# A change to a kernel

A Trainium2 kernel in raw Bass. Each change is traced through the code before it is run; then its result is given, and at the end why.

## The inputs

From the reference program:

~~~python
D_MODEL = 1024
BATCH = 1
SEQ = 256
DEPTH = 2
N_MIXERS = 2
D_FF = 4 * D_MODEL
NORM_EPS = 1e-6
GLA_HEADS = 4
GLA_DK = D_MODEL // 2 // GLA_HEADS
GLA_DV = D_MODEL // GLA_HEADS
GLA_GATE_RANK = 16
GLA_TAU = 16.0
GLA_CHUNK = 64
GLA_IN = 2 * GLA_HEADS * GLA_DK + 2 * D_MODEL + GLA_GATE_RANK
DIFF_HEADS = 8
DIFF_DH = D_MODEL // DIFF_HEADS // 2
DIFF_DV = 2 * DIFF_DH
DIFF_IN = 3 * D_MODEL
ROPE_THETA = 500000.0
ROPE_DIM = DIFF_DH // 4
Q_BLOCK = 128
N_GLA = (DEPTH + 1) // 2
N_DIFF = DEPTH // 2
EPS = 1e-6
BLOCK = 128
RET_HEADS = D_MODEL // 256
RET_DK = 256
RET_DV = 2 * RET_DK
RET_QK = RET_HEADS * RET_DK
RET_V = RET_HEADS * RET_DV
RET_IN = 2 * RET_QK + 2 * RET_V
ROPE_BASE = 10000.0
SB_HEADS = D_MODEL // 64
SB_DH = 64
SB_IN = 3 * SB_HEADS * SB_DH
D_FF_2 = 2816
CONV_W = 3
_drawn_inputs = setup_inputs
def setup_inputs(seed=0):
    out = dict(first_inputs(seed))
    for name, value in second_inputs(seed + 1).items():
        if name != "x":
            out[name + "_2"] = value
    return out
def setup_inputs(seed=0):
    import zlib
    import numpy as np
    out = dict(_drawn_inputs(seed))
    spreads = {}
    factors = {'gla_b_a': 3.28,
     'gla_b_r': 8.0,
     'gla_norm_g': 3.488,
     'diff_subln_g': 3.161,
     'sb_norm_2': 5.107,
     'ffn_norm_2': 3.095,
     'ffn_conv_b_2': 3.135,
     'final_norm_2': 2.82}
    for name, (base, spread) in spreads.items():
        noise = np.random.default_rng([zlib.crc32(name.encode()), seed]).standard_normal(out[name].shape)
        drawn = base * np.exp(spread * noise) if base else spread * noise
        out[name] = __import__('jax').numpy.asarray(drawn.astype(out[name].dtype))
    for name, factor in factors.items():
        out[name] = (out[name] * factor).astype(out[name].dtype)
    return out
~~~

## The kernel

This version passes the check below. Parts that the changes do not touch are left out, as marked.

~~~python
import math
import numpy as np
import concourse.bass as bass
from concourse import mybir
from contextlib import ExitStack
P = 128
T = 256
TT = T // P
D = 1024
KT = D // P
DEPTH = 2
F_MLP = 4 * D
# ... lines 13 to 15 left out
DH_, DDH, DDV = 8, 64, 128
ROPE_DIM, ROPE_THETA = 16, 500000.0
RH_, RDK, RDV = 4, 256, 512
SH_, SDH = 16, 64
# ... lines 20 to 22 left out
NSLOT = 4
CHUNK = 2048
# ... lines 25 to 29 left out
UNITS = F_MLP // 256
ADA_IN_MLP = {u: (2, 3, 3)[(u - 1) % 3] for u in range(1, 13)}
GROUPS = FT // 2
C_GV, C_GQ, C_GK, C_GR, C_GO = 0, 4, 6, 8, 12
C_M0 = 16
C_DQ = C_M0 + 2 * UNITS
C_DK, C_DV, C_DO = C_DQ + 4, C_DQ + 8, C_DQ + 12
C_M1 = C_DQ + 16
C_RQ = C_M1 + 2 * UNITS
C_RK, C_RV, C_RG, C_RO = C_RQ + 4, C_RQ + 8, C_RQ + 16, C_RQ + 24
C_F0 = C_RQ + 32
# ... lines 41 to 73 left out
        self.sem, self.n = sem, 0
# ... lines 75 to 78 left out
def build(nc, x_d, pos_d, stream_d, ada_d, cols_d, shp_d, retc_d, wa_d, wa2_d, br_d, gng_d, lam_d, sub_d,
# ... lines 80 to 85 left out
    with ctx:
        def sb(name, shape, dt=f32):
            return ctx.enter_context(nc.sbuf_tensor(name, shape, dt))
        def sem(name):
            return ctx.enter_context(nc.semaphore(name))
        raw = sb("raw", [P, NSLOT, CHUNK])
        w_hi = sb("w_hi", [P, NSLOT, CHUNK], f32r)
        w_lo = sb("w_lo", [P, NSLOT, CHUNK], f32r)
        x = sb("x", [P, TT, D])
        h_hi = sb("h_hi", [P, KT, T], f32r)
        h_lo = sb("h_lo", [P, KT, T], f32r)
        row = sb("row", [P, D])
        acc = sb("acc", [P, D])
        ada_offset = nc.sbuf_base
        ada = sb("ada", [P, ADA_RING, D])
        cols = sb("cols", [P, NCOL])
        shp = sb("shp", [P, NSHP])
        mod = sb("mod", [P, ADA_PARTS * KT])
        gsc = sb("gsc", [P, 4 * KT])
        csil = sb("csil", [P, KT])
        maskr = sb("maskr", [P, 5 * P], f32r)
        gng = sb("gng", [P, GDV])
        sub = sb("sub", [P, DDV])
        lamc = sb("lamc", [P, 4])
        rope = sb("rope", [P, 2, TT, ROPE_DIM // 2])
        posi = sb("posi", [P, TT], i32)
        ssq = sb("ssq", [P, 16])
        rstd = sb("rstd", [P, 16])
        el = sb("el", [P, GH_ * 4])
        stat = sb("stat", [P, 2, 16])
        arena_offset = nc.sbuf_base
        arena = sb("arena", [P, 12 * 1024])
        A0 = arena_offset
        def at(name, word, shape, dt=f32):
            return nc.alloc_sbuf_tensor_at(name, [P, *shape], dt, offset=A0 + 4 * word)
# ... lines 121 to 154 left out
        d_q = at("d_q", 0, [TT, D])
        d_k = at("d_k", 2048, [TT, D])
        d_v = at("d_v", 4096, [TT, D])
        d_qt = at("d_qt", 6144, [KT, T])
        d_kt = at("d_kt", 8192, [KT, T])
        d_rt = at("d_rt", 10240, [4, TT, 16, 8])
# ... lines 161 to 166 stand in the diff
        ang = at("ang", 10752, [4, TT, 8])
        r_q = at("r_q", 0, [KT, T])
        r_k = at("r_k", 2048, [KT, T])
        r_v = at("r_v", 4096, [TT, RH_ * RDV])
        r_g = at("r_g", 8192, [TT, RH_ * RDV])
        y_hi = at("y_hi", 0, [KT, T], f32r)
# ... lines 173 to 184 left out
        ps = ctx.enter_context(nc.psum_tensor("ps", [P, 8, 512], f32))
        ident = shp[:, S_ID:S_ID + P]
        raw_in = [sem(f"raw_in{i}") for i in range(NSLOT)]
        hi_done = [sem(f"hi_done{i}") for i in range(NSLOT)]
        lo_done = [sem(f"lo_done{i}") for i in range(NSLOT)]
        used = [sem(f"used{i}") for i in range(NSLOT)]
        ada_in = [sem(f"ada_in{i}") for i in range(ADA_RING)]
        early_in = [sem(f"early_in{i}") for i in range(2 * NSLOT)]
# ... lines 193 to 212 left out
        y_part = sem("y_part")
# ... lines 214 to 220 left out
        y_act = sem("y_act")
# ... lines 222 to 261 left out
        rope_k = sem("rope_k")
        dtr = sem("dtr")
        dtr_act = sem("dtr_act")
        ds_mm = sem("ds_mm")
        ds_max = sem("ds_max")
        ds_exp = sem("ds_exp")
# ... lines 268 to 273 stand in the diff
        rs_mm = sem("rs_mm")
        rsm_done = sem("rsm_done")
        ro_mm = sem("ro_mm")
        rsq = sem("rsq")
        rrs = sem("rrs")
        ry = sem("ry")
# ... lines 280 to 292 left out
        xf_done = sem("xf_done")
        lam_exp = sem("lam_exp")
        gsc_done = sem("gsc_done")
        wal_done = sem("wal_done")
        fin_done = sem("fin_done")
        sq_done = sem("sq_done")
# ... lines 299 to 313 stand in the diff
                return y_act, 4 * BY_ACT.index(y) + bank + 1
            return y_dve, 4 * BY_DVE.index(y) + bank + 1
        def y_written(y, bank):
            return (y_part, 3 * y + bank + 1) if bank < 3 else multiplied(Y_LAST[y])
        def split_of(stage, t, b):
            return HL_BASE[stage] + 4 * t + b + 1
# ... lines 320 to 323 left out
        def early_slot(s):
            r = s - ADA_RING
            if 0 <= r < 2 * NSLOT:
                return raw[:, r // 2, (r % 2) * D:(r % 2 + 1) * D], early_in[r], 16
            return ada[:, s % ADA_RING, :], ada_in[s % ADA_RING], 16 if s < ADA_RING else 32
        def slot_visit(c):
            return c if isinstance(c, tuple) else (c % NSLOT, c // NSLOT)
        def multiplied(c):
            s, v = slot_visit(c)
            return used[s], v + 1
# ... lines 334 to 341 left out
        STORED = list(range(NCHUNK))
        for c0 in (C_M0, C_M1):
# ... lines 344 to 350 left out
                STORED[ffn_chunk(c0, g, 2)] = c0 + min(3 * g + 4, 3 * GROUPS - 1)
        assert sorted(STORED) == list(range(NCHUNK))
        def tile_1(h):
            return h[:, 0:4, P:T]
        def four(a):
# ... lines 356 to 361 stand in the diff
            k = ap.shape[1]
            return ap.rearrange("p (o k) -> p o k", o=1).to_broadcast([P, n, k])
        @block.sync
        def _(sp):
            sp.dma_start(cols[:, :], cols_d).then_inc(cols_in, 16)
            for s in range(2 * KT):
                part, k = s % 2, s // 2
                if s >= ADA_RING + 2 * NSLOT:
                    if part:
                        sp.wait_ge(ada_pe, (s - 2 * NSLOT - ADA_RING) // 2 + 1)
                    else:
                        sp.wait_ge(ada_step, s - 2 * NSLOT - ADA_RING + 2)
# ... lines 374 to 377 left out
                first = (part * KT + k) * P
                place, landed, _ = early_slot(s)
                sp.dma_start(place, ada_d[first:first + P, :]).then_inc(landed, 16)
            for c in range(NSLOT):
# ... lines 382 to 384 left out
            for c in range(NSLOT, NCHUNK):
                s, v = slot_visit(c)
                first = STORED[c] * P
                sp.wait_ge(lo_done[s], v)
                sp.dma_start(raw[:, s, :], stream_d[first:first + P, :]).then_inc(raw_in[s], 16)
# ... lines 390 to 394 left out
        def _(pool):
# ... lines 396 to 422 left out
            pool.wait_ge(*y_read(Y_GR, 3))
            gate_bias(0)
            for h in range(GH_):
                pool.wait_ge(gsq_done, 2 * h + 2)
                inverse_rms(stat[:, 1, 2 * h:2 * h + 2], stat[:, 0, 2 * h:2 * h + 2], 2, GDV).then_inc(grs_done, 1)
# ... lines 428 to 434 left out
            for h in range(DH_):
                pool.wait_ge(do_act, h + 1)
                inverse_rms(stat[:, 1, 2 * h:2 * h + 2], stat[:, 0, 2 * h:2 * h + 2], 2, DDV).then_inc(drs, 1)
# ... lines 438 to 452 left out
            for h in range(RH_):
                pool.wait_ge(rsq, 2 * h + 2)
                inverse_rms(stat[:, 1, 2 * h:2 * h + 2], stat[:, 0, 2 * h:2 * h + 2], 2, RDV).then_inc(rrs, 1)
# ... lines 456 to 458 left out
        def _(act):
            ac = Count(act_chain)
            def hi(c):
# ... lines 462 to 467 left out
                act.activation(w_hi[:, s, :], raw[:, s, :], ACT.Copy).then_inc(hi_done[s], 1)
            def square(x_count, n, dst=sq_out):
                t, half = n // 2, n % 2
                if x_count:
                    act.wait_ge(x_done, x_count - 3 + n)
                part = slice(half * 512, (half + 1) * 512)
                act.activation(dst[:, t, part], x[:, t, part], ACT.Square, scale=D ** -0.5,
                               accum_out=ssq[:, 2 * half + t:2 * half + t + 1]).then_inc(ssq_done, 1)
            def square_scaled(n):
                t, half = n // 2, n % 2
                act.wait_ge(xf_done, n + 1)
                part = slice(half * 512, (half + 1) * 512)
                act.activation(sq_fg[t][:, half, :], xn[:, t, part], ACT.Square, scale=D ** -0.5,
                               accum_out=ssq[:, 6 + 2 * half + t:7 + 2 * half + t]).then_inc(ssq_done, 1)
            def norm_tile(stage, t, scale_col, bias_col):
                for b in range(4):
                    if b % 2 == 0:
                        act.wait_ge(tr_done, 4 * stage + 2 * t + b // 2 + 1)
                    for kt in (2 * b, 2 * b + 1):
                        src = ps[:, 4 + 2 * t + kt // 4, (kt % 4) * P:(kt % 4 + 1) * P]
                        last = act.activation(h32[:, kt, t * P:(t + 1) * P], src, ACT.Identity,
                                              bias=bias_col(kt) if bias_col else 0.0, scale=scale_col(kt))
# ... lines 490 to 494 left out
            def boundary(k, x_count, stage, scale_col, bias_col, c0, first=None, func=ACT.Copy):
# ... lines 496 to 515 left out
                if first is not None:
                    evacuate(first, 2, multiplied(c0), func)
                    evacuate(first, 3, multiplied(c0 + 1), func)
            def norm_rows(stage, scale_col, bias_col):
                for b in range(4):
                    act.wait_ge(tr_done, 4 * stage + b + 1)
                    for j in range(2):
                        kt = 2 * b + j
                        last = act.activation(h32[:, kt, :], ps[:, 4 + b, j * T:(j + 1) * T], ACT.Identity,
                                              bias=bias_col(kt) if bias_col else 0.0, scale=scale_col(kt))
                    if b == 3:
                        ac.inc(last)
                        act.wait_ge(act_chain, ac.n)
                        last = act.activation(h_hi[:, 2 * b:2 * b + 2, :], h32[:, 2 * b:2 * b + 2, :], ACT.Copy)
                    last.then_inc(hh_done, 1)
            def split_stage(stage, dst):
                for b in range(4):
                    act.wait_ge(tr_done, 4 * stage + b + 1)
                    act.activation(dst[:, 2 * b:2 * b + 2, :].rearrange("p k t -> p (k t)"), ps[:, 4 + b, :],
                                   ACT.Copy).then_inc(hh_done, 1)
            def read_y(y, dst, scale=1.0, func=ACT.Copy):
                for b in range(4):
                    act.wait_ge(*y_written(y, b))
                    act.activation(dst[:, b // 2, (b % 2) * 512:(b % 2 + 1) * 512], ps[:, b, :], func, scale=scale)\
                        .then_inc(y_act, 1)
            def gate_row():
                act.wait_ge(gate_mm, 1)
                for j in range(2):
                    last = act.activation(row[:, j * 512:(j + 1) * 512], ps[:, 6 + j, :], ACT.Copy, scale=-1.0)
# ... lines 545 to 551 left out
            act.activation(g_wah[:, :], g_wa[:, :], ACT.Copy).then_inc(wah_done, 1)
# ... lines 553 to 557 left out
            act.activation(lamc[:, 2:4], lamc[:, 0:2], ACT.Exp).then_inc(lam_exp, 1)
            act.activation(maskr[:, 0:P], ident, ACT.Copy)
            act.activation(maskr[:, P:4 * P], shp[:, S_CAUS:S_CAUS + 3 * P], ACT.Copy)
            act.activation(maskr[:, 4 * P:5 * P], shp[:, S_SBM:S_SBM + P], ACT.Copy).then_inc(mask_done, 1)
            act.wait_ge(ada_pe, KT)
            for j in range(2):
                act.activation(srow[0:1, j * 512:(j + 1) * 512], ps[0:1, 2 + j, :], ACT.Copy).then_inc(srow_done, 1)
# ... lines 565 to 567 left out
            for c in range(1, NSLOT):
                hi(c)
            act.wait_ge(abs_done, 1)
            ac.inc(act.activation(g_t[:, :, :], g_t[:, :, :], ACT.Exp, scale=-1.0))
# ... lines 572 to 576 left out
            act.activation(g_eb[:, :, :], g_b[:, :, :], ACT.Exp, scale=1.0 / GTAU)
            act.activation(g_en[:, :, :], g_b[:, :, :], ACT.Exp, scale=-1.0 / GTAU)
            act.activation(el[:, :], g_b[:, :, :].rearrange("p h (c j) -> p (h c) j", j=GCH)[:, :, GCH - 1],
                           ACT.Exp, scale=1.0 / GTAU)
            act.activation(g_es[:, :, :], g_t[:, :, :], ACT.Exp, scale=1.0 / GTAU).then_inc(eb_done, 1)
            hi(C_GV + 6)
            read_y(Y_GV, g_v)
            for c in range(C_GV + 3, C_GR + 2):
                hi(c + 4)
            for b in range(2):
                act.wait_ge(kt_mm, b + 1)
                act.activation(g_kst[:, 2 * b:2 * b + 2, :, :].rearrange("p h t k -> p (h t k)"), ps[:, 6 + b, :],
                               ACT.Copy).then_inc(kst_done, 1)
            for c in range(C_GR + 2, C_GO):
                hi(c + 4)
            for b in range(4):
                act.wait_ge(*y_read(Y_GR, b))
                g = g_r[:, b // 2, (b % 2) * 512:(b % 2 + 1) * 512]
                act.activation(g, g, ACT.Silu).then_inc(silu_done, 1)
            for h in range(GH_):
                act.wait_ge(go_mm, h + 1)
                for t in range(TT):
                    k = 2 * h + t
                    act.activation(h_hi[:, k, :], ps[:, h, t * GDV:(t + 1) * GDV], ACT.Square,
                                   accum_out=stat[:, 0, k:k + 1]).then_inc(gsq_done, 1)
            split_stage(TR_GO, h_hi)
            hi(C_M0)
            act.wait_ge(gsc_done, 2)
            boundary(1, X_GLA, TR_N1, lambda kt: gsc[:, KT + kt:KT + kt + 1],
                     lambda kt: mod[:, SH_C * KT + kt:SH_C * KT + kt + 1], C_M0, 0, ACT.Relu)
            def mlp(layer, c0):
                B = UNITS * layer
                for u in range(UNITS):
                    par = u % 2
                    act.wait_ge(*((fc_tr, 2 * layer + u + 1) if u < 2 else multiplied(mlp_up(c0, u))))
# ... lines 612 to 614 left out
                    if 2 <= u < UNITS - 1:
                        hi(mlp_up(c0, u) + 4)
                        act.wait_ge(*multiplied(mlp_down(c0, u - 2)))
                    act.wait_ge(relu_done, B + u + 1)
                    high = tile_1(h_hi) if u == UNITS - 1 else hid_hi[:, par, :, :].rearrange("p f (t c) -> p (f t) c", t=TT)
                    act.activation(high, four(m_r[:, par, :]), ACT.Square).then_inc(sqh_done, 1)
# ... lines 621 to 626 left out
            mlp(0, C_M0)
            act.wait_ge(gsc_done, 3)
            boundary(2, X_M0, TR_N2, lambda kt: gsc[:, 2 * KT + kt:2 * KT + kt + 1],
                     lambda kt: mod[:, (6 + SH_T) * KT + kt:(6 + SH_T) * KT + kt + 1], C_DQ)
            def d_features(dst, n):
                for b in range(4):
                    act.wait_ge(dtr, n + b + 1)
                    act.activation(dst[:, 2 * b:2 * b + 2, :].rearrange("p k t -> p (k t)"), ps[:, 4 + b, :],
                                   ACT.Copy).then_inc(dtr_act, 1)
            for c in range(C_DQ, C_DQ + 3):
                hi(c + 4)
            read_y(Y_DQ, d_q, DDH ** -0.5)
            for c in range(C_DQ + 3, C_DK + 3):
                hi(c + 4)
            read_y(Y_DK, d_k)
# ... lines 642 to 653 stand in the diff
                for i in range(2):
                    for t, first, n in ((1, 0, 2 * P), (0, 2 * P, P)):
                        k = 2 * i + t
                        last = act.activation(d_p[:, r, i, first:first + n], ps[:, d_bank(h) + i, first:first + n],
                                              ACT.Exp, bias=d_st[:, r, 0, k:k + 1], accum_out=d_st[:, r, 1, k:k + 1])
# ... lines 659 to 685 stand in the diff
            act.wait_ge(gsc_done, 4)
            boundary(3, X_DIFF, TR_N3, lambda kt: gsc[:, 3 * KT + kt:3 * KT + kt + 1],
                     lambda kt: mod[:, (6 + SH_C) * KT + kt:(6 + SH_C) * KT + kt + 1], C_M1, 1, ACT.Relu)
            mlp(1, C_M1)
            boundary(4, X_M1, TR_N4, lambda kt: cols[:, COL_RET + kt:COL_RET + kt + 1], None, C_RQ, 2)
            for c in range(C_RQ, C_RV + 3):
                hi(c + 4)
            read_y(Y_RV0, r_v[:, :, 0:D])
            for c in range(C_RV + 3, C_RV + 7):
                hi(c + 4)
            read_y(Y_RV1, r_v[:, :, D:2 * D])
            for c in range(C_RV + 7, C_RG + 3):
                hi(c + 4)
            read_y(Y_RG0, r_g[:, :, 0:D], 1.0, ACT.Silu)
            def r_squares(first):
                for k in range(first, first + 4):
# ... lines 702 to 704 left out
                    act.activation(r_sq[:, :], ps[:, 4 + k % 4, :], ACT.Square, accum_out=stat[:, 0, k:k + 1])\
# ... lines 706 to 709 left out
            split_stage(TR_RA, y_hi)
# ... lines 711 to 713 left out
            read_y(Y_RG1, r_g[:, :, D:2 * D], 1.0, ACT.Silu)
            hi(C_RO + 3)
            hi(C_RO + 4)
            split_stage(TR_RB, h_hi)
# ... lines 718 to 720 left out
            def ffn(layer, c0):
                def last_tap(g, value):
                    G = GROUPS * layer + g
                    act.wait_ge(*((fc_tr, 2 * (3 + 2 * layer) + value + 1) if g == 0 else
                                  multiplied(ffn_chunk(c0, g, value))))
                    if g >= 2:
                        act.wait_ge(hid_done, 2 * UNITS + G - 1)
                    for f in range(2):
                        k = COL_CONV + ((layer * 2 + value) * FT + 2 * g + f) * (CONV + 1)
                        last = act.activation(f_cv[:, g % 2, value, f, :],
                                              ps[:, 4 + 2 * (g % 2) + value, f * T:(f + 1) * T],
                                              ACT.Identity, bias=cols[:, k + 3:k + 4], scale=cols[:, k + 2:k + 3])
# ... lines 733 to 748 left out
            for n in range(2 * KT // 2):
                act.wait_ge(*((fc_tr, 2 * 4 + n + 1) if n < 2 else multiplied(C_SQ + n)))
                dst, m = (s_q, n) if n < 4 else (s_k, n - 4)
                act.activation(dst[:, 2 * m:2 * m + 2, :].rearrange("p k t -> p (k t)"), ps[:, 4 + n % 4, :], ACT.Copy,
                               scale=SDH ** -0.5 if n < 4 else 1.0).then_inc(c_act, 1)
# ... lines 754 to 767 left out
            def s_out(p):
                act.wait_ge(so_mm, p + 1)
                act.activation(h_hi[:, p, :], ps[:, so_bank(p), 0:T], ACT.Copy).then_inc(so_hi, 1)
            s_log(0)
            s_log(1)
            read_y(Y_SV, s_v)
# ... lines 774 to 788 left out
        def _(dve):
            dc = Count(dve_chain)
            def link(instruction):
                dc.inc(instruction)
                dve.wait_ge(dve_chain, dc.n)
            def lo(c):
                if not isinstance(c, tuple) and c >= NCHUNK:
                    return
                s, v = slot_visit(c)
                dve.wait_ge(hi_done[s], v + 1)
                dve.tensor_tensor(w_lo[:, s, :], raw[:, s, :], w_hi[:, s, :].bitcast(f32), ALU.subtract)\
                    .then_inc(lo_done[s], 1)
            def add_step(s, k, place, landed, fill, inc=1):
                dve.wait_ge(landed, fill)
                for half, done in ((slice(0, 512), ada_half), (slice(512, D), ada_step)):
                    rows, ck = place[:, half], csil[:, k:k + 1]
                    if k == 0:
                        dve.tensor_scalar(acc[:, half], rows, ck, None, ALU.mult).then_inc(done, inc)
                    else:
                        dve.wait_ge(done, s)
                        dve.scalar_tensor_tensor(acc[:, half], rows, ck, acc[:, half], ALU.mult, ALU.add)\
                            .then_inc(done, inc)
            def steps(first, n):
                for s in range(first, first + n):
# ... lines 813 to 850 left out
            def split_stage(stage, dst, src_hi):
                for b in range(4):
                    dve.wait_ge(hh_done, HL_BASE[stage] + b + 1)
                    dve.tensor_tensor(dst[:, 2 * b:2 * b + 2, :].rearrange("p k t -> p (k t)"), ps[:, 4 + b, :],
                                      src_hi[:, 2 * b:2 * b + 2, :].rearrange("p k t -> p (k t)").bitcast(f32),
                                      ALU.subtract).then_inc(hl_done, 1)
# ... lines 857 to 861 left out
            def row_gate(n):
                dve.wait_ge(ada_mm, ROW_GATES[n] + 1)
                dve.wait_ge(gate_in, 16 * (n + 1))
                for j in range(2):
                    half = slice(j * 512, (j + 1) * 512)
                    last = dve.tensor_tensor(row[:, half], row[:, half], ps[:, 6 + j, :], ALU.subtract)
                last.then_inc(mod_done, 1)
            def add_gated(y, b):
                dve.wait_ge(*y_written(y, b))
                half = slice((b % 2) * 512, (b % 2 + 1) * 512)
                dve.tensor_tensor(xn[:, b // 2, half], ps[:, b, :], row[:, half], ALU.mult).then_inc(y_dve, 1)
                dve.wait_ge(*y_read(y, b))
                dve.tensor_tensor(x[:, b // 2, half], x[:, b // 2, half], xn[:, b // 2, half], ALU.add)\
                    .then_inc(x_done, 1)
            def add_plain(y, b):
                dve.wait_ge(*y_written(y, b))
                half = slice((b % 2) * 512, (b % 2 + 1) * 512)
                dve.tensor_tensor(x[:, b // 2, half], x[:, b // 2, half], ps[:, b, :], ALU.add).then_inc(x_done, 1)
# ... lines 880 to 935 left out
            dve.tensor_reduce(lamc[:, 0:2], lamp[:, :, :], AX, ALU.add).then_inc(lam_sum, 1)
# ... lines 937 to 980 left out
            for n in range(2):
                dve.wait_ge(*multiplied(C_GQ + n))
# ... lines 983 to 993 left out
            for n in range(2):
                dve.wait_ge(*multiplied(C_GK + n))
# ... lines 996 to 1012 left out
            def state(h):
# ... lines 1014 to 1018 left out
                link(dve.tensor_copy(st[:, 0, :], kv[0]))
                link(dve.scalar_tensor_tensor(st[:, 1, :], st[:, 0, :], el[:, 4 * h + 1:4 * h + 2], kv[1],
# ... lines 1021 to 1026 left out
            for b in range(4):
                dve.wait_ge(*y_written(Y_GR, b))
                half = slice((b % 2) * 512, (b % 2 + 1) * 512)
                dve.tensor_tensor(g_r[:, b // 2, half], ps[:, b, :], row[:, half], ALU.add).then_inc(y_dve, 1)
# ... lines 1031 to 1035 left out
            link(last)
            for h in range(GH_):
# ... lines 1038 to 1040 left out
                for t in range(TT):
                    last = dve.scalar_tensor_tensor(g_o[:, t, h * GDV:(h + 1) * GDV], ps[:, h, t * GDV:(t + 1) * GDV],
                                                    stat[:, 1, 2 * h + t:2 * h + t + 1],
                                                    g_r[:, t, h * GDV:(h + 1) * GDV], ALU.mult, ALU.mult)
                last.then_inc(o_done, 1)
            split_stage(TR_GO, h_lo, h_hi)
            lo(C_GR + 7)
            steps(4 * KT + 4, 4)
            lo(C_GO + 4)
# ... lines 1050 to 1052 left out
            boundary(add_gated, Y_GOUT, 1, TR_N1, C_M0)
            def mlp(layer, c0):
                B = UNITS * layer
                part = 5
                for u in range(UNITS):
# ... lines 1058 to 1064 left out
                    high, low = (tile_1(h) if u == UNITS - 1 else b[:, par, :, :].rearrange("p f (t c) -> p (f t) c", t=TT)
                                 for h, b in ((h_hi, hid_hi), (h_lo, hid_lo)))
                    dve.tensor_tensor(low, four(m_sq[:, par, :]), high.bitcast(f32), ALU.subtract).then_inc(hid_done, 1)
# ... lines 1068 to 1083 left out
            mlp(0, C_M0)
            norm_scale(2, 6 + SC_T)
            dve.wait_ge(gate_done, 1)
            boundary(add_gated, Y_M0, 2, TR_N2, C_DQ)
            def rotate(q, done):
# ... lines 1089 to 1101 left out
                link(each(ALU.mult, r[3], a1, sin))
# ... lines 1103 to 1105 left out
            for e in range(4):
                lo(C_DQ + e + 4)
                steps(9 * KT + 2 * e, 2)
            dve.wait_ge(rope_done, 1)
            dve.wait_ge(*(y_read(Y_DQ, 3)))
            rotate(d_q, rope_q)
            for e in range(4):
                lo(C_DK + e + 4)
# ... lines 1114 to 1116 left out
                if e == 2:
                    steps(10 * KT + 2, 2)
                    dve.wait_ge(*(y_read(Y_DK, 3)))
# ... lines 1120 to 1122 left out
            def d_maxima(h):
                dve.wait_ge(ds_mm, h + 1)
                b, r = d_bank(h), h % 3
                m = d_st[:, r, 0, :].rearrange("p (i t) -> p i t", i=2)
                dve.tensor_reduce(m[:, :, 1], ps[:, b:b + 2, 0:2 * P], AX, ALU.max, negate=True)
                dve.tensor_reduce(m[:, :, 0], ps[:, b:b + 2, 2 * P:3 * P], AX, ALU.max, negate=True).then_inc(ds_max, 1)
# ... lines 1129 to 1142 stand in the diff
                last.then_inc(da_done, 1)
            def d_transposed(h):
                dve.wait_ge(dat_mm, h + 1)
                if h >= 5:
                    dve.wait_ge(do_mm, h - 4)
                dve.tensor_copy(d_at[h % 5][:, :], ps[:, d_bank(h), 0:3 * P]).then_inc(dat_done, 1)
            def d_scale(h):
                dve.wait_ge(drs, h + 1)
                for t in range(TT):
                    o = d_o[:, t, h * DDV:(h + 1) * DDV]
                    last = dve.scalar_tensor_tensor(o, o, stat[:, 1, 2 * h + t:2 * h + t + 1], sub[:, :],
                                                    ALU.mult, ALU.mult)
                last.then_inc(o_done, 1)
            d_maxima(0)
            d_maxima(1)
            d_combine(0)
            d_maxima(2)
            for h in range(DH_):
# ... lines 1161 to 1175 stand in the diff
            lo(C_DV + 7)
            lo(C_DO + 4)
            norm_scale(3, 6 + SC_C)
            row_gate(1)
            dve.wait_ge(mod_done, 6 + GA_T + 1)
            boundary(add_gated, Y_DOUT, 3, TR_N3, C_M1)
            mlp(1, C_M1)
            dve.wait_ge(mod_done, 6 + GA_C + 1)
            def add_final(b):
                add_gated(Y_M1, b)
                t, half = b // 2, slice((b % 2) * 512, (b % 2 + 1) * 512)
                dve.wait_ge(x_done, X_M1 - 3 + b)
                dve.tensor_tensor(xn[:, t, half], x[:, t, half], acc[:, half], ALU.mult).then_inc(xf_done, 1)
            def both_means(t):
                dve.wait_ge(ssq_done, ssq_before(4) + 4 * t + 4)
                link(dve.scalar_tensor_tensor(ssq[:, 10 + 2 * t:11 + 2 * t], ssq[:, t:t + 1], EPS, ssq[:, 2 + t:3 + t],
                                              ALU.add, ALU.add))
                link(dve.scalar_tensor_tensor(ssq[:, 11 + 2 * t:12 + 2 * t], ssq[:, 10 + 2 * t:11 + 2 * t], EPS,
# ... lines 1194 to 1207 left out
            lo(C_RQ + 1)
# ... lines 1209 to 1218 left out
            lo(C_RQ + 2)
            lo(C_RQ + 3)
            dve.wait_ge(retc_in, 16)
            for n in range(2 * RH_):
                dst, h = (r_q, n) if n < RH_ else (r_k, n - RH_)
                dve.wait_ge(*((fc_tr, 2 * 2 + n + 1) if n < 2 else multiplied(C_RQ + n)))
# ... lines 1225 to 1232 left out
                lo(C_RQ + n + 4)
# ... lines 1234 to 1241 left out
            def r_gated(h):
                dve.wait_ge(rrs, h + 1)
                for t in range(TT):
                    k = 2 * h + t
                    dve.wait_ge(*y_read((Y_RG0, Y_RG1)[h // 2], 2 * t + h % 2))
                    g = r_g[:, t, h * RDV:(h + 1) * RDV]
                    dve.scalar_tensor_tensor(g, ps[:, 4 + k % 4, :], stat[:, 1, k:k + 1], g, ALU.mult, ALU.mult)\
# ... lines 1249 to 1252 left out
            split_stage(TR_RA, y_lo, y_hi)
# ... lines 1254 to 1259 left out
            split_stage(TR_RB, h_lo, h_hi)
            for c in range(C_RO + 1, C_RO + 5):
                lo(c + 4)
            boundary(add_plain, Y_ROUT, 5, TR_N5, C_F0)
            def ffn(layer, c0):
                def earlier_taps(g, value):
                    G = GROUPS * layer + g
                    dve.wait_ge(cv_act if value else cg_act, G + 1)
                    for back in (1, 2):
# ... lines 1269 to 1273 left out
                        if back == 1:
                            link(last)
                    last.then_inc(cv_dve if value else cg_dve, 1)
                c = c0 + 4
                for g in range(GROUPS):
# ... lines 1279 to 1286 left out
                    link(dve.tensor_tensor(f_p[:, par, :, :], f_cv[:, par, 0, :, :], f_cv[:, par, 1, :, :], ALU.mult))
                    pieces = lambda a: a.rearrange("p f (t c) -> p (f t) c", t=TT)
                    if g == GROUPS - 1:
                        high, low = tile_1(h_hi), tile_1(h_lo)
                    else:
                        high, low = pieces(hid_hi[:, par, :, :]), pieces(hid_lo[:, par, :, :])
                        if g >= 2:
                            dve.wait_ge(*multiplied(ffn_chunk(c0, g - 2, 2)))
                    link(dve.tensor_copy(high, pieces(f_p[:, par, :, :])))
                    dve.tensor_tensor(low, pieces(f_p[:, par, :, :]), high.bitcast(f32), ALU.subtract).then_inc(hid_done, 1)
# ... lines 1297 to 1346 left out
        def _(pe):
            def chunk_ready(c):
                s, v = slot_visit(c)
                pe.wait_ge(hi_done[s], v + 1)
                pe.wait_ge(lo_done[s], v + 1)
                return s
            def rows(c, lhs_hi, lhs_lo, start, stop, bank_free=None):
                s = chunk_ready(c)
                def step(k, t, n, p):
                    first = start and k == 0 and p == 0
# ... lines 1357 to 1361 left out
                if stop:
                    for t in range(TT):
                        for n in range(2):
# ... lines 1365 to 1367 left out
                            if 2 * t + n < 3:
                                last.then_inc(y_part, 1)
# ... lines 1370 to 1376 left out
            def last_two(a, b, lhs, ready, between):
                slots = chunk_ready(a), chunk_ready(b)
                for t in range(TT):
                    for n in range(2):
                        for second, s in enumerate(slots):
                            if t == n == 0 and second:
                                pe.wait_ge(*ready)
                            for k in range(2):
                                high, low = lhs(second, k, t)
# ... lines 1386 to 1392 left out
                        if 2 * t + n < 3:
                            last.then_inc(y_part, 1)
                last.then_inc(used[slots[1]], 1)
            def last_three(chunks, lhs, ready, between, middle=None):
                slots = []
                for t in range(TT):
                    for third, c in enumerate(chunks):
# ... lines 1400 to 1408 left out
                        for n in range(2):
                            for k in range(2):
                                high, low = lhs(third, k, t)
# ... lines 1412 to 1415 left out
                            if third == 2 and 2 * t + n < 3:
                                last.then_inc(y_part, 1)
# ... lines 1418 to 1434 left out
            def first_two(c0, k, stage, i):
                slots = chunk_ready(c0), chunk_ready(c0 + 1)
                for t in range(TT):
                    for second, s in enumerate(slots):
                        for kt in range(KT):
                            if not second and kt % 2 == 0:
                                pe.wait_ge(hl_done, split_of(stage, t, kt // 2))
                            high, low = h_hi[:, kt, t * P:(t + 1) * P], h_lo[:, kt, t * P:(t + 1) * P]
# ... lines 1443 to 1458 left out
            def first_rows(a, k, stage):
                for t in range(TT):
                    for i in range(3):
                        s = (a + i) % NSLOT if t else chunk_ready(a + i)
                        pe.wait_ge(hl_done, split_of(stage, t, i))
                        for kk in range(2):
                            kt = 2 * i + kk
                            high, low = h_hi[:, kt, t * P:(t + 1) * P], h_lo[:, kt, t * P:(t + 1) * P]
# ... lines 1467 to 1486 left out
            def cols_chunk(c, bank, between=None):
                s = chunk_ready(c)
                for f in range(2):
# ... lines 1490 to 1492 left out
                    for kt in range(KT):
                        first = kt * T + f * P
# ... lines 1495 to 1558 left out
            for kt in range(KT):
# ... lines 1560 to 1562 left out
                pe.matmul(out, wa(g_wah, kt), h_hi[:, kt, :], start=kt == 0, stop=False)
                pe.matmul(out, wa(g_wah, kt), h_lo[:, kt, :], start=False, stop=False)
                last = pe.matmul(out, wa(g_wal, kt), h_hi[:, kt, :], start=False, stop=kt == KT - 1)
# ... lines 1566 to 1574 left out
            for n in range(2):
                cols_chunk(C_GQ + n, 4 + n)
# ... lines 1577 to 1582 left out
            h_rows(C_GR, 0, 4, lambda b: y_read(Y_GV, b))
# ... lines 1584 to 1602 left out
            def chunk_states(h):
                if h < 2:
                    pe.wait_ge(sm_done, 2)
                    pe.wait_ge(kst_done, 2)
                    pe.wait_ge(*y_read(Y_GV, 3))
# ... lines 1608 to 1610 left out
                for c, out in enumerate((ps[:, b, 0:GDV], ps[:, b + 1, 0:GDV], ps[:, b, GDV:2 * GDV])):
                    part = slice((c % 2) * GCH, (c % 2 + 1) * GCH)
# ... lines 1613 to 1615 left out
            def g_output(h):
                pe.wait_ge(st_done, h + 1)
                pe.wait_ge(*y_read(Y_GR, h))
# ... lines 1619 to 1633 left out
            h_rows(C_GO, 0, 4, fresh=TR_GO)
# ... lines 1635 to 1637 left out
            last_three(range(C_GO + 1, C_GO + 4), h_pair(1), lambda i: (hl_done, HL_BASE[TR_GO] + i + 2),
# ... lines 1639 to 1661 left out
            mlp(0, C_M0, TR_N1)
# ... lines 1663 to 1672 left out
            first_rows(C_DQ, 2, TR_N2)
            h_rows(C_DQ + 3, 3, 4, fresh=TR_N2)
            for i in range(4):
                h_rows(C_DK + i, i, 4, lambda b: y_read(Y_DQ, b))
                if i == 1:
                    sum_part(9, 4)
# ... lines 1679 to 1708 stand in the diff
                for f, b in half:
                    pe.matmul(ps[:, b, T:T + P], d_qt[f, h, 0:P], d_kt[f, h, 0:P], start=False, stop=True,
                              skip_group_check=True)
                for f, b in half:
                    last = pe.matmul(ps[:, b, P:3 * P], maskr[:, 0:P], maskr[:, P:3 * P], start=False, stop=True,
                                     skip_group_check=True)
                last.then_inc(ds_mm, 1)
            def d_turn(h):
                pe.wait_ge(da_done, h + 1)
                for j in range(3):
                    last = pe.transpose(ps[:, d_bank(h), j * P:(j + 1) * P], d_p[:, h % 3, 0, j * P:(j + 1) * P], ident)
# ... lines 1720 to 1763 stand in the diff
                       lambda: norm_tile(3, 0), lambda: row_gate(1))
            mlp(1, C_M1, TR_N3)
            first_two(C_RQ, 4, TR_N4, 2)
            for n in range(2, 2 * RH_):
                if n >= 4:
                    pe.wait_ge(c_dve, N_C_RET + n - 3)
                cols_chunk(C_RQ + n, 4 + n % 4)
# ... lines 1771 to 1774 left out
            for i in range(4):
                h_rows(C_RV + 4 + i, i, 4, lambda b: y_read(Y_RV0, b))
            pe.wait_ge(rqk_done, 2 * RH_)
            for h in range(RH_):
                for first, keys, queries in ((0, slice(0, P), slice(0, T)), (T, slice(P, T), slice(P, T))):
                    n = queries.stop - queries.start
                    for kk in range(2):
                        last = pe.matmul(ps[:, 4 + h, first:first + n], r_k[:, 2 * h + kk, keys],
                                         r_q[:, 2 * h + kk, queries], start=kk == 0, stop=kk == 1)
                last.then_inc(rs_mm, 1)
            for i in range(4):
                h_rows(C_RG + i, i, 4, lambda b: y_read(Y_RV1, b))
            def r_outputs(first):
                for k in range(first, first + 4):
# ... lines 1789 to 1795 left out
            g_rows = lambda i: h_rows(C_RG + 4 + i, i, 4, lambda b: y_read(Y_RG0, b))
# ... lines 1797 to 1805 left out
            for i in range(2):
                h_rows(C_RO + i, i, 8, lambda b: y_read(Y_RG1, b), y_hi, y_lo)
# ... lines 1808 to 1852 left out
            def s_scores(p):
                if p >= 3:
                    pe.wait_ge(sexp, p - 2)
                half = [(slice(i * SDH, (i + 1) * SDH), s_bank(p) + i) for i in range(2)]
                for f, b in half:
                    pe.matmul(earlier_key(ps[:, b, 0:3 * P]), s_k[f, p, 0:P],
                              s_q[f, p, :].rearrange("p (j c) -> p j c", j=2), start=True, stop=True)
                for f, b in half:
                    pe.matmul(ps[:, b, P:2 * P], s_k[f, p, P:T], s_q[f, p, P:T], start=False, stop=True,
                              skip_group_check=True)
                for f, b in half:
# ... lines 1864 to 1875 left out
            def s_output(p):
# ... lines 1877 to 1879 left out
                half = [(slice(i * SDH, (i + 1) * SDH), 2 * p + i, s_b[:, p % 3, 0, i, :]) for i in range(2)]
                for f, h, a in half:
                    pe.matmul(ps[f, so_bank(p), 0:T].rearrange("p (j c) -> p j c", j=2),
                              s_v[:, 0, h * SDH:(h + 1) * SDH], earlier_key(a), start=True, stop=False)
                for f, h, a in half:
# ... lines 1885 to 1892 left out
            pe.wait_ge(*y_read(Y_SV, 3))
# ... lines 1894 to 1934 left out
    def rows(w, first=0, n=D):
# ... lines 1936 to 2012 left out
~~~

## The check

Each version is built for the chip and then run in the instruction-level simulator with its race detector on. The run must end, and the outputs must be finite and agree with the reference within bounds. A version can fail by a data race, a semaphore race, a deadlock, NaN or inf, wrong values, a read of memory that it has not written, or a refusal by the build. The simulator fills memory that was never written with NaN and refuses most reads of bytes that still belong to an earlier tile.

## Change 1, to the kernel above

~~~diff
--- before.py
+++ after.py
@@ -161,6 +161,8 @@
         d_p = at("d_p", 0, [3, 2, 3 * P])
         d_at = [at(f"d_at{h}", 2304 + 3 * P * h, [3 * P]) for h in range(4)] + [sb("d_at4", [P, 3 * P])]
         d_st = at("d_st", 3840, [3, 3, 4])
+        d_inv = at("d_inv", 3880, [DH_, 4])
+        d_sq = sb("d_sq", [P, 2 * TT, DDV])
         d_o = at("d_o", 10240, [TT, D])
         lamv = at("lamv", 10240, [256])
         lamp = at("lamp", 10496, [2, 64])
@@ -268,6 +270,8 @@
         da_done = sem("da_done")
         dat_mm = sem("dat_mm")
         dat_done = sem("dat_done")
+        dv_mm = sem("dv_mm")
+        dv_act = sem("dv_act")
         do_mm = sem("do_mm")
         do_act = sem("do_act")
         drs = sem("drs")
@@ -299,15 +303,15 @@
         rqk_done = sem("rqk_done")
         block = ctx.enter_context(nc.Block())
         (TR_N0, TR_GO, TR_N1, TR_N2, TR_DO, TR_N3, TR_N4, TR_RA, TR_RB, TR_N5, TR_N6, TR_N7) = range(12)
-        (Y_GV, Y_GR, Y_GOUT, Y_M0, Y_DQ, Y_DK, Y_DV, Y_DOUT, Y_M1, Y_RV0, Y_RV1, Y_RG0, Y_RG1, Y_ROUT, Y_F0,
-         Y_SV, Y_SOUT, Y_F1) = range(18)
-        BY_ACT = [Y_GV, Y_DQ, Y_DK, Y_DV, Y_RV0, Y_RV1, Y_RG0, Y_RG1, Y_SV]
+        (Y_GV, Y_GR, Y_GOUT, Y_M0, Y_DQ, Y_DK, Y_DOUT, Y_M1, Y_RV0, Y_RV1, Y_RG0, Y_RG1, Y_ROUT, Y_F0,
+         Y_SV, Y_SOUT, Y_F1) = range(17)
+        BY_ACT = [Y_GV, Y_DQ, Y_DK, Y_RV0, Y_RV1, Y_RG0, Y_RG1, Y_SV]
         BY_DVE = [Y_GR, Y_GOUT, Y_M0, Y_DOUT, Y_M1, Y_ROUT, Y_F0, Y_SOUT, Y_F1]
         X_GLA, X_M0, X_DIFF, X_M1, X_RET, X_F0, X_SB, X_F1 = range(4, 36, 4)
         NORM_STAGES = (TR_N1, TR_N2, TR_N3, TR_N4, TR_N5, TR_N6, TR_N7)
         HL_BASE = [sum(8 if s in NORM_STAGES else 4 for s in range(stage)) for stage in range(13)]
         N_C_RET = 4
-        Y_LAST = [C_GQ - 1, C_GO - 1, C_M0 - 1, C_DQ - 1, C_DK - 1, C_DV - 1, C_DO - 1, C_M1 - 1, C_RQ - 1,
+        Y_LAST = [C_GQ - 1, C_GO - 1, C_M0 - 1, C_DQ - 1, C_DK - 1, C_DV - 1, C_M1 - 1, C_RQ - 1,
                   C_RV + 3, C_RG - 1, C_RG + 3, C_RO - 1, C_F0 - 1, C_SQ - 1, C_SO - 1, C_F1 - 1, NCHUNK - 1]
         def y_read(y, bank):
             if y in BY_ACT:
@@ -356,6 +360,8 @@
             return a.rearrange("p (j c) -> p j c", j=4)
         def d_bank(h):
             return (2, 4, 6)[h % 3]
+        def do_bank(h):
+            return d_bank(h) + 1 if h < 6 else h - 6
         def s_bank(p):
             return (4, 6, 2)[p % 3]
         def bcast(ap, n):
@@ -642,12 +648,12 @@
             hi(C_DK + 7)
             d_features(d_qt, 0)
             act.preload_act_table_set("natural_log_exp_and_others")
+            def d_values(g, t):
+                act.wait_ge(*((dv_mm, 2 * g + t + 1) if 2 * g + t < 7 else multiplied(C_DV + 3)))
+                act.activation(d_v[:, t, g * T:(g + 1) * T], ps[:, t, 0:T], ACT.Copy).then_inc(dv_act, 1)
+            d_values(0, 0)
+            d_values(0, 1)
             d_features(d_kt, 4)
-            def d_values(n):
-                half = slice(n * 512, (n + 1) * 512)
-                for t in range(TT):
-                    act.wait_ge(*y_written(Y_DV, 2 * n + t))
-                    act.activation(d_v[:, t, half], ps[:, t, :], ACT.Copy).then_inc(y_act, 1)
             def d_exp(h):
                 act.wait_ge(ds_max, h + 1)
                 r = h % 3
@@ -659,27 +665,41 @@
                 last.then_inc(ds_exp, 1)
             def d_out(h):
                 act.wait_ge(do_mm, h + 1)
-                out = ps[:, h % 2, 0:T].rearrange("p (t k) -> p t k", t=TT)
+                if h >= 2:
+                    act.wait_ge(do_act, h - 1)
+                out = ps[:, do_bank(h), 0:T].rearrange("p (t k) -> p t k", t=TT)
                 for t in range(TT):
-                    act.activation(h_lo[:, 2 * (h % 2) + t, 0:DDV], out[:, t, :], ACT.Square,
-                                   accum_out=stat[:, 0, 2 * h + t:2 * h + t + 1])
-                act.activation(d_o[:, :, h * DDV:(h + 1) * DDV], out, ACT.Copy).then_inc(do_act, 1)
+                    act.activation(d_sq[:, 2 * (h % 2) + t, :], out[:, t, :], ACT.Square,
+                                   scale=d_inv[:, h, t:t + 1], accum_out=stat[:, 0, 2 * h + t:2 * h + t + 1])
+                for t in range(TT):
+                    last = act.activation(d_o[:, t, h * DDV:(h + 1) * DDV], out[:, t, :], ACT.Identity,
+                                          scale=d_inv[:, h, t:t + 1])
+                last.then_inc(do_act, 1)
+            d_values(1, 0)
             d_exp(0)
             d_exp(1)
-            d_values(0)
+            d_values(1, 1)
             d_exp(2)
+            d_out(0)
+            d_values(2, 0)
             d_exp(3)
+            d_out(1)
+            d_exp(4)
+            d_values(2, 1)
+            d_out(2)
+            d_exp(5)
+            d_out(3)
+            d_values(3, 0)
             hi(C_DV + 4)
-            d_exp(4)
-            d_exp(5)
+            d_exp(6)
+            d_out(4)
+            d_values(3, 1)
+            d_exp(7)
+            d_out(5)
+            d_out(6)
+            d_out(7)
+            split_stage(TR_DO, h_hi)
             hi(C_DV + 5)
-            d_exp(6)
-            d_values(1)
-            d_out(0)
-            d_exp(7)
-            for h in range(1, DH_):
-                d_out(h)
-            split_stage(TR_DO, h_hi)
             hi(C_DV + 6)
             hi(C_DV + 7)
             hi(C_M1)
@@ -1129,14 +1149,10 @@
             def d_combine(h):
                 r = h % 3
                 dve.wait_ge(ds_exp, h + 1)
-                link(dve.reciprocal(d_st[:, r, 2, :], d_st[:, r, 1, :]))
-                dve.tensor_scalar(d_st[:, r, 2, 2:4], d_st[:, r, 2, 2:4], lamc[:, 0:1], None, ALU.mult)
-                parts = ((1, 0, 2 * P), (0, 2 * P, P))
-                for t, a, n in parts:
-                    last = dve.tensor_scalar(d_p[:, r, 0, a:a + n], d_p[:, r, 0, a:a + n],
-                                             d_st[:, r, 2, t:t + 1], None, ALU.mult)
-                link(last)
-                for t, a, n in parts:
+                link(dve.reciprocal(d_inv[:, h, :], d_st[:, r, 1, :]))
+                link(dve.scalar_tensor_tensor(d_st[:, r, 2, 2:4], d_st[:, r, 1, 0:2], lamc[:, 0:1], d_inv[:, h, 2:4],
+                                              ALU.mult, ALU.mult))
+                for t, a, n in ((1, 0, 2 * P), (0, 2 * P, P)):
                     last = dve.scalar_tensor_tensor(d_p[:, r, 0, a:a + n], d_p[:, r, 1, a:a + n],
                                                     d_st[:, r, 2, 2 + t:3 + t], d_p[:, r, 0, a:a + n],
                                                     ALU.mult, ALU.add)
@@ -1161,15 +1177,14 @@
                 d_transposed(h)
                 if h + 1 < DH_:
                     d_combine(h + 1)
+                if h == 4:
+                    lo(C_DV + 4)
                 if h + 3 < DH_:
                     d_maxima(h + 3)
-                if h == 2:
-                    lo(C_DV + 4)
-                if h >= 5:
-                    d_scale(2 * h - 10)
-                    d_scale(2 * h - 9)
-            d_scale(DH_ - 2)
-            d_scale(DH_ - 1)
+                if h >= 2:
+                    d_scale(h - 2)
+            d_scale(6)
+            d_scale(7)
             split_stage(TR_DO, h_lo, h_hi)
             lo(C_DV + 5)
             lo(C_DV + 6)
@@ -1679,30 +1694,31 @@
             pe.wait_ge(rope_q, 1)
             pe.wait_ge(mod_done, 10)
             d_transposes(d_q, 0)
-            def d_value_piece(n, i, t):
+            def d_value_piece(g, t, i):
                 if i == 0:
-                    pe.wait_ge(*(y_read(Y_DV, t) if n else y_read(Y_DK, t)))
-                s = (C_DV + i) % NSLOT if n or t else chunk_ready(C_DV + i)
+                    pe.wait_ge(*((dv_act, 2 * g + t - 1) if g else y_read(Y_DK, t)))
+                s = (C_DV + i) % NSLOT if g or t else chunk_ready(C_DV + i)
                 for k in range(2):
                     kt = 2 * i + k
                     high, low = h_hi[:, kt, t * P:(t + 1) * P], h_lo[:, kt, t * P:(t + 1) * P]
                     for p in range(3):
-                        w = (w_hi, w_lo, w_hi)[p][:, s, k * D + n * 512:k * D + (n + 1) * 512]
-                        last = pe.matmul(ps[:, t, :], (high, high, low)[p], w, start=kt == p == 0,
+                        w = (w_hi, w_lo, w_hi)[p][:, s, k * D + g * T:k * D + (g + 1) * T]
+                        last = pe.matmul(ps[:, t, 0:T], (high, high, low)[p], w, start=kt == p == 0,
                                          stop=kt == KT - 1 and p == 2)
-                if n and t:
+                if g == 3 and t:
                     last.then_inc(used[s], 1)
                 elif i == 3:
-                    last.then_inc(y_part, 1)
+                    last.then_inc(dv_mm, 1)
             def d_value_pieces(first, count):
                 for q in range(first, first + count):
-                    d_value_piece(q // 8, q % 8 // 2, q % 2)
-            d_value_pieces(0, 4)
+                    d_value_piece(q // 8, q // 4 % 2, q % 4)
+            d_value_pieces(0, 8)
             pe.wait_ge(rope_k, 1)
             d_transposes(d_k, 4)
             def d_scores(h):
                 if h >= 3:
                     pe.wait_ge(dat_done, h - 2)
+                    pe.wait_ge(do_act, h - 2)
                 half = [(slice(i * DDH, (i + 1) * DDH), d_bank(h) + i) for i in range(2)]
                 for f, b in half:
                     pe.matmul(ps[:, b, 0:T], d_qt[f, h, P:T], d_kt[f, h, :], start=True, stop=True)
@@ -1720,44 +1736,29 @@
                 last.then_inc(dat_mm, 1)
             def d_output(h):
                 pe.wait_ge(dat_done, h + 1)
-                if h >= 2:
-                    pe.wait_ge(do_act, h - 1)
+                pe.wait_ge(dv_act, 2 * (h // 2) + 2)
                 v = lambda t: d_v[:, t, h * DDV:(h + 1) * DDV]
-                o = lambda t: ps[:, h % 2, t * P:(t + 1) * P]
+                o = lambda t: ps[:, do_bank(h), t * P:(t + 1) * P]
                 at = d_at[h % 5]
                 pe.matmul(o(1), at[:, 0:P], v(0), start=True, stop=False)
                 pe.matmul(o(1), at[:, P:2 * P], v(1), start=False, stop=True)
                 pe.matmul(o(0), at[:, 2 * P:3 * P], v(0), start=True, stop=True).then_inc(do_mm, 1)
-            d_value_pieces(4, 2)
+            d_value_pieces(8, 4)
             pe.wait_ge(mask_done, 1)
             pe.wait_ge(*y_read(Y_DK, 3))
             pe.wait_ge(dtr_act, 8)
             for h in range(3):
                 d_scores(h)
-            d_value_pieces(6, 2)
-            d_turn(0)
-            d_scores(3)
-            d_value_pieces(8, 1)
-            for h in range(1, 4):
+            d_value_pieces(12, 4)
+            for h, first, count in ((0, 16, 4), (1, 20, 3), (2, 23, 3), (3, 26, 3), (4, 29, 3)):
                 d_turn(h)
-                d_value_pieces(7 + 2 * h, 1)
+                d_value_pieces(first, 1)
+                d_output(h)
+                d_value_pieces(first + 1, count - 1)
                 d_scores(h + 3)
-                d_value_pieces(8 + 2 * h, 1)
-            d_value_pieces(15, 1)
-            d_turn(4)
-            d_scores(7)
-            pe.wait_ge(*y_read(Y_DV, 3))
-            d_output(0)
-            d_output(1)
-            d_turn(5)
-            d_output(2)
-            d_output(3)
-            d_turn(6)
-            d_output(4)
-            d_output(5)
-            d_turn(7)
-            d_output(6)
-            d_output(7)
+            for h in range(5, DH_):
+                d_turn(h)
+                d_output(h)
             transposes(TR_DO, d_o, lambda b: (o_done, GH_ + 2 * b + 2))
             h_rows(C_DO, 0, 4, fresh=TR_DO)
             last_three(range(C_DO + 1, C_DO + 4), h_pair(1), lambda i: (hl_done, HL_BASE[TR_DO] + i + 2),
~~~

### Trace

1. The hunks, in order.
   - Arena: `d_inv` at word 3880, [8,4]; new `d_sq`, [P,4,128] f32, 2048 bytes per partition.
   - Semaphores `dv_mm` and `dv_act` are added.
   - `Y_DV` leaves the enumeration, `BY_ACT` and `Y_LAST`.
   - `do_bank(h)`: banks 3,5,7,3,5,7,0,1.
   - ACT: `d_values(g, t)` reads `ps[:, t, 0:T]`. `d_out` squares into `d_sq` with scale `d_inv` and writes `d_o` by Identity with the same scale. The issue order is new.
   - DVE: `d_combine` no longer normalises the first map. `lo(C_DV + 4)` and the `d_scale` calls move.
   - PE: value pieces go by (g, t, i) with 256 columns. `d_scores` also waits on `do_act`, `d_output` also waits on `dv_act`, and the order is new.

2. Arena words. `d_p` is 3·2·384 = 2304 words, 0..2304. `d_at` 0 to 3 end at 2304+4·384 = 3840. `d_st` takes 36 words, 3840..3876. `d_inv` takes 3880..3912, below `d_v` at 4096. It lies on the tail of `d_k`. Its first write follows `ds_exp` 1, which follows `ds_max` and then `ds_mm`, and PE issues those scores after `pe.wait_ge(dtr_act, 8)`, when the transposes of `d_k` have been read out. That is closed.

3. Space grows by 2 KiB. `ADA_RING`, `NCOL` and `NSHP` are left out, so the total cannot be formed. A small doubt stays.

4. Renumbering. The old `Y_LAST[6] = C_DO - 1` belonged to `Y_DV` and is the entry removed. The old pieces gave `y_part` three increments and ACT gave `y_act` four. All are gone, so `3 * y + bank + 1` and `4 * BY_ACT.index(y)` stay in step for `Y_DOUT` and later. Every printed use of `Y_DV` is replaced.

5. Arithmetic. Index k is 2i+t. `d_inv[h]` is 1/s over all four sums. The second map's factor is s0[t]·lamc·(1/s1[t]), from `d_st[:, r, 1, 0:2]`, `lamc[:, 0:1]` and `d_inv[:, h, 2:4]`. So `d_p` becomes P0 + P1·lamc·s0/s1, and scaling by `d_inv[:, h, t:t + 1]` gives P0/s0 + lamc·P1/s1, as before. Square computes func(scale·in), so the mean square is of the normalised output. Both small DVE results pass through `link`, which the Trainium skill requires for a same-engine read after write. The last two operations write separate column ranges.

6. Does ACT see `d_inv` in time? The chain is `d_combine(h)`, `da_done`, `d_turn`, `dat_mm`, `dat_done`, `d_output`, `do_mm`, `d_out(h)`. Each h has its own row, so no later combine overwrites it. All the new DVE operands are SBUF. ACT reading PSUM with a [P,1] scale is legal.

7. Reuse of `d_sq`: slot 2·(h%2)+t comes back at h+2. `act.wait_ge(do_act, h - 1)` orders it: for h=2 value 1, from `d_out(0)`, already issued. The old dump in `h_lo` had to go because the value pieces now read `h_lo` during `d_out`.

8. Value counts. Piece q gives g=q//8, t=q//4%2, i=q%4.
   - `dv_mm` rises at q=3,7,...,27, seven times. The eighth group signals `used` at q=28..31, and `d_values(3,1)` waits on `multiplied(C_DV + 3)`, which is q=31.
   - Bank reuse: `(dv_act, 2 * g + t - 1)` is exactly the read of (g-1,t). At q=8 it is 1; at q=28 it is 6. For g=0 the wait is `y_read(Y_DK, t)`.
   - Columns `k * D + g * T` match `d_v[:, t, g * T:...]`. Head h reads group h//2, covered by `2 * (h // 2) + 2`.
   - `hi(C_DK + 7)`, which is chunk C_DV+3, precedes the first values, so q=6 and q=7 have their high half. The DVE loop's `lo(C_DK + e + 4)` at e=3 gives the low half. Nothing printed there waits for those pieces.

9. PSUM banks. `d_output(0)` writes bank 3 after `da_done` 1, so exp and maxima have finished with it. `d_transposed(0)` reads bank 2, a different bank. `d_scores(3)` rewrites banks 2 and 3 after `dat_done` 1 and `do_act` 1. Middle: `d_scores(5)` needs `dat_done` 3 and `do_act` 3 for banks 6 and 7. Heads 6 and 7 use banks 0 and 1 after `dv_act` 8. The start flag of `o(0)` clears bits after `o(1)` is complete, so nothing is lost.
   Could TR_DO overwrite an unread output? `transposes` is given the wait (o_done, GH_+2b+2). Bank 7 (b=3) needs `d_scale(7)`, hence `do_act` 8. Bank 5's output of head 4 was read before `d_scores(7)`. `h_rows(C_DO, 0, 4, ...)` into banks 0..3 follows all four on PE. That closes.

10. Deadlock, opening. ACT runs `d_features(d_qt, 0)`, values (0,0) and (0,1), then `d_features(d_kt, 4)`. PE issues pieces 0..7 before `d_transposes(d_k, 4)`, so `dv_mm` 2 arrives. Pieces 8..11 need `dv_act` 1 and 2 at most. Scores 0 to 2 follow, then pieces 12..15 with `dv_act` 2.
   ACT: values(1,0), exp 0, exp 1, values(1,1), exp 2. DVE: maxima 0 and 1, combine 0, maxima 2. All are satisfied.

11. Deadlock, steady trips.
   - PE h=0: turn 0, q16 (`dv_act` 3), output 0, q17..19, scores 3 on `do_act` 1. ACT reaches `d_out(0)` after exp 2, then values(2,0) on `dv_mm` 5, then exp 3 from maxima 3.
   - h=1: output 1 needs transposed 1, behind maxima 3; scores 3 is already issued. Scores 4 needs `d_out(1)`, behind exp 3.
   - h=2: ACT `d_out(2)` sits behind values(2,1), which needs q23, issued before output 2. Scores 5 follows, then exp 5.
   - h=3: q26, output 3, q27, q28, scores 6. ACT: `d_out(3)`, values(3,0) on q27, `hi(C_DV + 4)` on `used` from q28, exp 6.
   - h=4: `d_out(4)`, issued before values(3,1), releases scores 7. DVE's `lo(C_DV + 4)` waits for a `hi` already ahead of exp 6.

12. Deadlock, tail. Combine 6 at h=5 needs `ds_exp` 7; combine 7 at h=6 needs `ds_exp` 8, from exp 7, which follows maxima 7 at h=4. Output 6 needs `dv_act` 8, issued by ACT before exp 7. `d_scale(h - 2)` needs `do_act` h-1: at h=7 that is `d_out(5)`, after exp 7. ACT's split waits on PE transposes, which need scales 6 and 7 on DVE, issued before DVE's own split. `hi(C_DV + 5)` after the split meets `lo(C_DV + 5)` in the same position. No cycle is found.

13. Early writes. `d_v` is now written before `d_features(d_kt, 4)`; it overlaps neither `d_q`, `d_k`, `d_qt` nor `d_rt`. `d_o` at 10240 covers `d_rt`, but `d_out(0)` follows `rope_k` through PE. The aliases in the unprinted arena lines cannot be checked here. `d_p` reuse is closed by `ds_max` h+4, after scores h+3, which PE issues behind `dat_done` h+1. `d_at` reuse keeps `do_mm` h-4.

14. No fault was found. The riskiest new access is `d_output(h)` into a score bank, closed by `pe.wait_ge(do_act, h - 2)` together with `da_done`. What stays open is the SBUF total and any unprinted alias of `d_v`. The forecast is a pass.

Verdict before the run: it passes the check (chance of passing: 85 in 100).

### Result

The version passed the check. It also gave the right result on a Trainium2 chip.

## Why change 1 passed

A near version failed with a data race:

~~~text
PsumBankConflict: PSUM bank conflict (core 0): Activation READ(ps) and the earlier PE WRITE(ps) both use PSUM bank 0, partitions 0-31, and nothing orders them: the earlier instruction is PE instruction #2131 and engine Activation is only synchronized with PE instructions through #2112.
Prior Instruction I-7309 :  PE Matmult out=[dt.float32@ps_set+256:[[4096, 128], [1, 256]]] in=[dt.float32r@w_hi_set+6144:[[8192, 128], [1, 256]], dt.float32r@h_hi_set+1664:[[2048, 128], [1, 128]]] start_tensor_calc=False stop_tensor_calc=False tile_size=(128, 128) tile_position=(0, 0) 
[cut]
~~~

From that version to this one (the hunks that bear on the fault; 4 others are left out):

~~~diff
--- before.py
+++ after.py
@@ -360,4 +361,6 @@
         def d_bank(h):
             return (2, 4, 6)[h % 3]
+        def do_bank(h):
+            return d_bank(h) + 1 if h < 6 else h - 6
         def s_bank(p):
             return (4, 6, 2)[p % 3]
@@ -648,5 +651,5 @@
             def d_values(g, t):
                 act.wait_ge(*((dv_mm, 2 * g + t + 1) if 2 * g + t < 7 else multiplied(C_DV + 3)))
-                act.activation(d_v[:, t, g * T:(g + 1) * T], ps[:, 0, t * T:(t + 1) * T], ACT.Copy).then_inc(dv_act, 1)
+                act.activation(d_v[:, t, g * T:(g + 1) * T], ps[:, t, 0:T], ACT.Copy).then_inc(dv_act, 1)
             d_values(0, 0)
             d_values(0, 1)
@@ -663,7 +666,9 @@
             def d_out(h):
                 act.wait_ge(do_mm, h + 1)
-                out = ps[:, 1, (h % 2) * T:(h % 2 + 1) * T].rearrange("p (t k) -> p t k", t=TT)
+                if h >= 2:
+                    act.wait_ge(do_act, h - 1)
+                out = ps[:, do_bank(h), 0:T].rearrange("p (t k) -> p t k", t=TT)
                 for t in range(TT):
-                    act.activation(h_lo[:, 2 * (h % 2) + t, 0:DDV], out[:, t, :], ACT.Square,
+                    act.activation(d_sq[:, 2 * (h % 2) + t, :], out[:, t, :], ACT.Square,
                                    scale=d_inv[:, h, t:t + 1], accum_out=stat[:, 0, 2 * h + t:2 * h + t + 1])
                 for t in range(TT):
@@ -1692,5 +1697,5 @@
             def d_value_piece(g, t, i):
                 if i == 0:
-                    pe.wait_ge(*((dv_act, 2 * g + t - 1) if g else y_read(Y_DK, 0)))
+                    pe.wait_ge(*((dv_act, 2 * g + t - 1) if g else y_read(Y_DK, t)))
                 s = (C_DV + i) % NSLOT if g or t else chunk_ready(C_DV + i)
                 for k in range(2):
@@ -1699,5 +1704,5 @@
                     for p in range(3):
                         w = (w_hi, w_lo, w_hi)[p][:, s, k * D + g * T:k * D + (g + 1) * T]
-                        last = pe.matmul(ps[:, 0, t * T:(t + 1) * T], (high, high, low)[p], w, start=kt == p == 0,
+                        last = pe.matmul(ps[:, t, 0:T], (high, high, low)[p], w, start=kt == p == 0,
                                          stop=kt == KT - 1 and p == 2)
                 if g == 3 and t:
@@ -1714,4 +1719,5 @@
                 if h >= 3:
                     pe.wait_ge(dat_done, h - 2)
+                    pe.wait_ge(do_act, h - 2)
                 half = [(slice(i * DDH, (i + 1) * DDH), d_bank(h) + i) for i in range(2)]
                 for f, b in half:
@@ -1732,8 +1738,6 @@
                 pe.wait_ge(dat_done, h + 1)
                 pe.wait_ge(dv_act, 2 * (h // 2) + 2)
-                if h >= 2:
-                    pe.wait_ge(do_act, h - 1)
                 v = lambda t: d_v[:, t, h * DDV:(h + 1) * DDV]
-                o = lambda t: ps[:, 1, (h % 2) * T + t * P:(h % 2) * T + (t + 1) * P]
+                o = lambda t: ps[:, do_bank(h), t * P:(t + 1) * P]
                 at = d_at[h % 5]
                 pe.matmul(o(1), at[:, 0:P], v(0), start=True, stop=False)
~~~

The tightest place is the value product. After the (g, 0) half is finished, ACT reads it while PE goes on with (g, 1). This holds because `ps[:, t, 0:T]` puts the halves in banks 0 and 1. The refill of (g, t) waits on `(dv_act, 2 * g + t - 1)`, the count reached by the read of (g-1, t).

The near version wrote `ps[:, 0, t * T:(t + 1) * T]`, both halves in bank 0. Its message fits piece q=7: `ps_set+256` is t=1, `w_hi_set+6144` is slot 3 with g=0, and `h_hi_set+1664` is kt 6, t=1. The ACT read is not printed. It is likely `d_values(0, 0)`, which is released by `dv_mm` 1, the end of q=3, and has no order against pieces 4 to 7. Disjoint columns do not help. The message names the bank and partitions 0-31, and the Trainium skill's PSUM page likewise says that two engines collide per bank and 32-partition quadrant.

The near version also kept every output in bank 1, with head h+1 writable while head h was read. That is the same hazard, not run separately. `do_bank(h)`, with `pe.wait_ge(do_act, h - 2)` before the scores return to those banks, removes it.

The trace in hindsight. The forecast was right. Step 8 decided the value banks: "exactly the read of (g-1,t)" holds, for example 1 at q=8 and 6 at q=28. It did not say that (g, 1) is written during the read of (g, 0), which is where the near version broke. Step 10 is false in "Pieces 8..11 need `dv_act` 1 and 2 at most": they are g=1, t=0 and wait only for 1; the 2 belongs to q=12. Step 8 is false in "q=6 and q=7 have their high half": chunk C_DV+3 is i=3, so in group 0 it is used by q=3 and q=7, while q=6 is i=2; the order against `hi(C_DK + 7)` holds all the same. Step 14 holds: for heads 3 to 5 the wait in `d_scores(h)` puts the read of head h-3 before `d_output(h)` writes that bank again, and `pe.wait_ge(dat_done, h + 1)`, through `da_done`, puts the maxima and exp of head h before it. Steps 3 and 13 rested on left-out lines; the pass settles the space total and shows no harmful alias.

To carry over. When a product is cut into pieces that one engine reads while PE computes the next, check that the piece being read and the piece being written lie in different PSUM banks or different 32-partition quadrants, not merely different columns, and that each refill waits for the read of the same bank and quadrant.
